# A change to a kernel

A Trainium2 kernel in raw Bass. Each change is traced through the code before it is run; then its result is given, and at the end why.

## The inputs

From the reference program:

~~~python
D_MODEL = 1024
BATCH = 1
SEQ = 512
DEPTH = 2
MLA_HEADS = 8
MLA_NOPE_DIM = 128
MLA_ROPE_DIM = 64
MLA_V_DIM = 128
MLA_Q_RANK = 384
MLA_KV_RANK = 256
ROPE_THETA = 10000.0
SWA_Q_HEADS = 16
SWA_KV_HEADS = 4
SWA_HEAD_DIM = 64
WINDOW = 128
REL_BUCKETS = 32
REL_MAX_DIST = 128
D_FF = 4 * D_MODEL
BLOCK = 128
LN_EPS = 1e-5
RMS_EPS = 1e-6
DEPTH_2 = 1
CONV_W = D_MODEL // 2
N_HEADS = 8
HEAD_DIM = (D_MODEL - CONV_W) // N_HEADS
ATTN_W = N_HEADS * HEAD_DIM
IN_COLS = 3 * CONV_W + 3 * ATTN_W
CONV_K = 3
D_FF_2 = 2816
PLE_DIM = 256
DILATED_PAIRS = ((128, 1), (512, 4), (2048, 16))
EPS = 1e-6
_drawn_inputs = setup_inputs
def setup_inputs(seed=0):
    out = dict(first_inputs(seed))
    for name, value in second_inputs(seed + 1).items():
        if name != "x":
            out[name + "_2"] = value
    return out
def setup_inputs(seed=0):
    import zlib
    import numpy as np
    out = dict(_drawn_inputs(seed))
    spreads = {}
    factors = {'mla_g_q': 8.0,
     'mla_g_kv': 8.0,
     'swa_sinks': 8.0,
     'rel_bias': 3.158,
     'conv_b_2': 8.0,
     'q_norm_g_2': 4.221,
     'k_norm_g_2': 4.064,
     'ffn_conv_b_2': 8.0,
     'g_ple_2': 21.594}
    for name, (base, spread) in spreads.items():
        noise = np.random.default_rng([zlib.crc32(name.encode()), seed]).standard_normal(out[name].shape)
        drawn = base * np.exp(spread * noise) if base else spread * noise
        out[name] = __import__('jax').numpy.asarray(drawn.astype(out[name].dtype))
    for name, factor in factors.items():
        out[name] = (out[name] * factor).astype(out[name].dtype)
    return out
~~~

## The kernel

This version passes the check below. Parts that the changes do not touch are left out, as marked.

~~~python
from contextlib import ExitStack
import numpy as np
import concourse.bass as bass
from concourse import mybir
ALU = mybir.AluOpType
ACT = mybir.ActivationFunctionType
F32 = mybir.dt.float32
F32R = mybir.dt.float32r
P = 128
T = 512
D = 1024
KT = D // P
BANK = 512
SLAB = 2048
# ... lines 15 to 18 left out
HEAD_SCALE = 64.0 ** -0.5
# ... lines 20 to 34 left out
MIX_ATT = 103
PLE_PROJ = 105
FFN_A, FFN_A_DOWN = 106, 118
# ... lines 38 to 40 left out
FF_A, FF_B = 12, 10
# ... lines 42 to 44 left out
SUM_READY = {"mla_q": 1, "mla_kv": 2, "ln": 2, "conv": 19, "ffn": 20, "ple": 21}
# ... lines 46 to 48 left out
X_IN, MLA_O, LN_0, LN_1, SWA_O, LN_2, LN_3, MIX_Y, FFN_X, PLE_X = 0, 8, 16, 32, 48, 56, 72, 88, 96, 104
# ... lines 50 to 55 left out
def place(g):
    if g in THIRDS:
        return 2
    return (g + sum(g > n for n in THIRDS)) % 2
# ... lines 60 to 87 left out
        self.tiles = [list(range(first[i], i + 1)) for i in range(4)]
# ... lines 89 to 106 left out
CAUSAL, BAND = Heads(False), Heads(True)
def program(nc, slabs, x_t, ple_t, vecs, rel_bias, onehot, line_mask, rope, mats, causal, dilated, out):
    ctx = ExitStack()
    with ctx:
# ... lines 111 to 115 left out
        w_hi = [keep(f"w_hi{s}", [P, SLAB], F32R) for s in range(2)]
        w_lo = [keep(f"w_lo{s}", [P, SLAB], F32R) for s in range(2)]
# ... lines 118 to 123 left out
        tmp = keep("tmp", [P, 2, 2, T])
# ... lines 125 to 141 left out
        ps = ctx.enter_context(nc.psum_tensor("ps", [P, 8, BANK], F32))
        floors = [0]
        def part(floor, *specs):
            made = []
            with ExitStack() as shared:
                if floor:
                    floors[0] += 1
                    shared.enter_context(nc.sbuf_tensor(f"floor{floors[0]}", [P, floor], F32))
# ... lines 150 to 184 left out
        p_raw, p_hi, p_lo, mix_part, _ = part(
# ... lines 186 to 190 left out
        h_hi, h_lo, top = part(0, ("h_hi", [P, FF_A, T], F32R), ("h_lo", [P, FF_A, T], F32R))
        gate, gconv, silu, ffh, top = part(
            top, ("gate", [P, 2, T + 2], F32), ("gconv", [P, 2, T], F32), ("silu", [P, 2, T], F32),
            ("ffh", [P, 2, T], F32))
# ... lines 195 to 202 left out
        cast_hi, cast_lo = sem("cast_hi"), sem("cast_lo")
        slab_done = sem("slab_done")
        slab_read = sem("slab_read")
        act_ready = sem("act_ready")
        x_landed = [sem(f"x_landed{i}") for i in range(len(PIECES))]
        x_hi = sem("x_hi")
        const_landed, p_landed = sem("const_landed"), sem("p_landed")
        eps_set, warm_set = sem("eps_set"), sem("warm_set")
        act_link, dve_link = sem("act_link"), sem("dve_link")
        sq_done = sem("sq_done")
        sum_ready, mean_done = sem("sum_ready"), sem("mean_done")
# ... lines 214 to 225 left out
        v_zeroed, u_zeroed = sem("v_zeroed"), sem("u_zeroed")
# ... lines 227 to 230 left out
        ff_step, h_ready = sem("ff_step"), sem("h_ready")
        proj_done, proj_read = sem("proj_done"), sem("proj_read")
        part_done, part_read = sem("part_done"), sem("part_read")
        last_done, last_read = sem("last_done"), sem("last_read")
        p_split, sig_done, out_ready, stored = (sem("p_split"), sem("sig_done"),
                                                          sem("out_ready"), sem("stored"))
        class Attention:
            def __init__(self, name, heads, score_banks, trans_bank, ahead):
                self.h, self.score_banks, self.trans_bank, self.ahead = heads, score_banks, trans_bank, ahead
                self.scored = sem(name + "_scored")
                self.biased = sem(name + "_biased")
# ... lines 242 to 255 left out
        dil = Attention("dil", CAUSAL, [0, 0], 3, 1)
# ... lines 257 to 263 left out
        def head_values(g, e):
            b = banks(g)
            return ps[:, b:b + 2, :].rearrange("p t (x e c) -> p (t x) e c", e=2, c=64)[:, :, e, :]
        assert all(slab_width(g) == SLAB for g in range(SWA_KV, FFN_A_DOWN))
        def banks(g):
            flip = MLA_OUT <= g < MLP0 or g >= MIX_OUT
            return 2 * ((g + flip) % 2)
# ... lines 271 to 278 left out
        def last_bank(n):
            return (banks(PLE_GATE + 3), banks(PLE_GATE + 3) + 1, 4)[n]
        def att_bank(t):
            return (0, 1, 2, 7, 3, 4, 5, 6)[t]
        def out_banks(g):
            return 4 if g - 2 in AFTER_NORM else banks(g)
        block = ctx.enter_context(nc.Block())
        @block.sync
        def _(sp):
# ... lines 288 to 294 left out
                sp.dma_start(dst, src).then_inc(const_landed, 16)
            with sp.Fori(1, SLABS // 2) as n:
                for s in range(2):
                    sp.wait_ge(cast_lo, n * 2 + (s - 1))
                    sp.dma_start(stage[s][:, :], slabs[bass.ds(n * 2 + s, 1)].rearrange("a p w -> p (a w)"))\
                      .then_inc(landed[s], 16)
        @block.gpsimd
        def _(pool):
            nc.gpsimd.memset(tmp[:, 0, 0, 0:3 * P], 0.0).then_inc(warm_set, 1)
            nc.gpsimd.memset(eps[:, 0:1], LN_EPS).then_inc(eps_set, 1)
            nc.gpsimd.memset(eps[:, 1:2], RMS_EPS).then_inc(eps_set, 1)
            pool.wait_ge(slab_done, SWA_KV + 1)
            for v in (sv_hi, sv_lo):
# ... lines 308 to 318 stand in the diff
            links = [0]
            def link(ins):
                links[0] += 1
                ins.then_inc(act_link, 1)
                act.wait_ge(act_link, links[0])
            def cast(g, more=0, width=None):
                if g >= SLABS:
                    return
                s, p, w = g % 2, place(g), width or slab_width(g)
                act.wait_ge(landed[s], 16 * (g // 2 + s) + more * 8)
                if g >= 2:
                    act.wait_ge(slab_done, place_free(g) + more)
                nc.scalar.activation(w_hi[p][:, 0:w], stage[s][:, 0:w], ACT.Copy).then_inc(cast_hi, 1)
# ... lines 332 to 335 left out
            def rstd_copy(name, dst, bank):
                act.wait_ge(spread_done, NORM[name])
                nc.scalar.activation(dst[:, :], ps[:, bank, :], ACT.Copy).then_inc(rstd_ready, 1)
            def load_table(func):
                link(nc.scalar.activation(table_mark[:, :], eps[:, 0:1], func))
            def exps(a, prob, u, sink=None):
                h = a.h
                for k, i in enumerate(h.order):
                    n = 4 * (u % 16) + i
                    act.wait_ge(a.biased, 4 * u + k + 1)
# ... lines 346 to 352 left out
            def turn_hi(a, pt_hi, u):
                for n, w in enumerate(a.h.segments):
# ... lines 355 to 357 left out
                    nc.scalar.activation(pt_hi[:, BANK * n:BANK * n + w], ps[:, a.trans_bank + n, 0:w],
                                         ACT.Copy).then_inc(a.turn_hi, 1)
# ... lines 360 to 362 left out
            load_table(ACT.Copy)
            for p, (a, b) in enumerate(PIECES):
                c = slice(2 * P * a, 2 * P * b)
                act.wait_ge(first_landed[p], 16)
                nc.scalar.activation(w_hi[0][:, c], stage[0][:, c], ACT.Copy)\
                    .then_inc(first_hi if p < len(PIECES) - 1 else cast_hi, 1)
                act.wait_ge(x_landed[p], 16)
                nc.scalar.activation(act_hi[:, a:b, :], y[:, a:b, :], ACT.Copy).then_inc(x_hi, 1)
# ... lines 371 to 377 left out
            for j in range(3):
                g = MLA_IN + j
                b = banks(g)
                act.wait_ge(slab_done, g + 1)
                if j < 2:
                    nc.scalar.activation(c_raw[:, 2 * j:2 * j + 2, :], ps[:, b:b + 2, :], ACT.Copy)
                    nc.scalar.activation(tmp[:, j, :, :], ps[:, b:b + 2, :], ACT.Square).then_inc(c_read, 1)
                else:
                    act.wait_ge(c_split, 1)
                    nc.scalar.activation(rope_raw[:, :], ps[:, b + 1, :], ACT.Copy).then_inc(rope_in, 1)
                    nc.scalar.activation(c_raw[:, 4, :], ps[:, b, :], ACT.Copy)
                    nc.scalar.activation(tmp[:, 0, 0, :], ps[:, b, :], ACT.Square).then_inc(c_read, 1)
                cast(g + 2)
            root("mla", 8)
            for t in range(5):
                act.wait_ge(c_full, t + 1)
                nc.scalar.activation(c_hi[:, t, :], c_raw[:, t, :], ACT.Copy).then_inc(c_split, 1)
            act.wait_ge(rope_out, 1)
            nc.scalar.activation(kr_hi[:, :], rope_cos[:, :], ACT.Copy).then_inc(rope_hi, 1)
            for half in range(2):
                g = MLA_HALF + 4 * half
                for p in range(2):
# ... lines 400 to 409 left out
                    nc.scalar.activation(qr_hi[:, p, :], rope_cos[:, :], ACT.Copy).then_inc(rope_hi, 1)
                for p, dst in ((2, kn_hi), (3, mv_hi)):
                    b = 4 * (p - 2)
                    act.wait_ge(slab_done, g + p + 1)
                    for q in range(2):
                        nc.scalar.activation(dst[:, 2 * q:2 * q + 2, :], ps[:, b + 2 * q:b + 2 * q + 2, :],
                                             ACT.Copy).then_inc(proj_hi, 1)
# ... lines 417 to 419 left out
                def mla_out(u):
                    act.wait_ge(mla.mixed, u + 1)
                    nc.scalar.activation(act_hi[:, u, :], ps[:, 6 + u % 2, :], ACT.Copy).then_inc(mla.out_hi, 1)
# ... lines 423 to 437 left out
            def layer_norm(first, n, gain, beta, last=False):
# ... lines 439 to 441 left out
                nc.scalar.activation(tmp[:, 0, :, :], y[:, 0:2, :], ACT.Square).then_inc(sq_done, 1)
# ... lines 443 to 447 left out
                def squares(h, j):
# ... lines 449 to 520 left out
            nc.scalar.activation(halves(swa_k_hi[:, :, :]), by_halves(banks(g)), ACT.Copy).then_inc(proj_hi, 1)
# ... lines 522 to 538 left out
            def swa_out(t):
                act.wait_ge(swa.out_read, t + 1)
                nc.scalar.activation(o_hi[:, t, :], (stat, rstd)[t % 2][:, :], ACT.Copy).then_inc(swa.out_hi, 1)
# ... lines 542 to 544 left out
            for p in range(8):
                if p == 1:
                    act.wait_ge(swa.biased, 16)
                    load_bias(8, 4, strips_landed)
                elif p == 3:
                    act.wait_ge(swa.biased, 32)
# ... lines 551 to 562 left out
                elif p == 7:
                    act.wait_ge(swa.biased, 64)
# ... lines 565 to 570 left out
                nc.scalar.activation((sum1, sum2)[p % 2][:, :], ps[:, 4, :], ACT.Copy).then_inc(den_copied, 1)
# ... lines 572 to 576 left out
            for p in range(4):
                act.wait_ge(act_ready, LN_3 + 8 + 2 * p + 2)
                if p >= 2:
                    act.wait_ge(mix_sq, p - 1)
                nc.scalar.activation(tmp[:, p % 2, :, :], y[:, 2 * p:2 * p + 2, :], ACT.Square).then_inc(sq_done, 1)
# ... lines 582 to 587 left out
            def conv_squares(i):
                act.wait_ge(conv_done, i + 1)
                nc.scalar.activation(tmp[:, 1, :, :], yc[:, 2 * i:2 * i + 2, :], ACT.Square).then_inc(sq_done, 1)
            conv_squares(0)
            def conv_hi(t):
                act.wait_ge(conv_done, 2 + t + 1)
                nc.scalar.activation(o_hi[:, t, :], yc[:, t, :], ACT.Copy).then_inc(mix_hi, 1)
            def qk_hi(half, p):
                g = (DIL_A, DIL_B)[half]
                dst, raw, scale = ((dq_hi, tmp[:, 0, :, :], HEAD_SCALE), (dk_hi, k_raw, 1.0))[p]
                act.wait_ge(slab_read, g + p + 1)
                nc.scalar.activation(tmp[:, 1, :, :], raw, ACT.Square).then_inc(qk_sq, 1)
# ... lines 600 to 602 left out
                elif half:
                    conv_hi(2)
                if half and p:
                    root("k1", 16)
# ... lines 607 to 613 left out
                nc.scalar.activation(dst[:, :, :], raw, ACT.Copy, scale=scale).then_inc(proj_hi, 1)
            def v_hi(half):
                g = (DIL_A, DIL_B)[half]
                act.wait_ge(slab_read, g + 3)
                nc.scalar.activation(dv_hi[:, :, :], tmp[:, 0, :, :], ACT.Copy).then_inc(proj_hi, 1)
            def dil_out(u):
                r, t = 64 * (u % 2), u // 2
                act.wait_ge(dil.mixed, u + 1)
                nc.scalar.activation(o_hi[r:r + 64, 4 + t, :], ps[r:r + 64, 6, :], ACT.Copy,
                                     scale=vec[r:r + 64, VEC["g_oa"] + t:VEC["g_oa"] + t + 1])\
                    .then_inc(dil.out_hi, 1)
# ... lines 625 to 627 left out
            def dil_head(u):
                if u % 4 < 3:
                    exps(dil, d_prob, u + 1)
# ... lines 631 to 637 left out
            exps(dil, d_prob, 0)
            for u in range(4):
# ... lines 640 to 642 left out
                elif u == 2:
                    cast(DIL_B)
                turn_hi(dil, d_pt_hi, u)
# ... lines 646 to 648 left out
            load_table(ACT.Sqrt)
            conv_squares(1)
            root("conv")
            qk_hi(1, 0)
            qk_hi(1, 1)
            load_table(ACT.Exp)
            conv_hi(3)
            v_hi(1)
            exps(dil, d_prob, 4)
            cast(MIX_OUT + 1)
            for u in range(4, 8):
                dil_head(u)
                turn_hi(dil, d_pt_hi, u)
# ... lines 662 to 677 stand in the diff
            def proj_part(n):
                t, m = PROJ_PARTS[n]
                b = att_bank(t)
                if n < 4:
                    act.wait_ge(proj_done, n + 1)
                else:
                    act.wait_ge(slab_done, PLE_PROJ + 1)
                nc.scalar.activation(proj[:, t:t + m, :], ps[:, b:b + m, :], ACT.Copy)\
# ... lines 686 to 693 stand in the diff
            for n in range(3):
                proj_part(n)
            rms_out(slab_read, MIX_ATT + 2, [6, 7], 3, "g_ffn")
            for n in range(3, 5):
                proj_part(n)
            cast(FFN_A + 1)
            cast(FFN_A + 2)
            root("ffn")
            load_table(ACT.Silu)
            rstd_copy("ffn", rstd, 7)
            for rnd, (first, down, before, count) in enumerate(((FFN_A, FFN_A_DOWN, 0, FF_A),
                                                                (FFN_B, FFN_B_DOWN, FF_A, FF_B))):
                def gated(b, more, tile):
                    act.wait_ge(conv_done, 6 + before + b + 1 + more)
                    nc.scalar.activation(silu[:, b, :], gconv[:, b, :], ACT.Silu).then_inc(silu_done, 1)
                    act.wait_ge(ffh_done, before + b + 1 + more)
                    nc.scalar.activation(h_hi[:, tile, :], ffh[:, b:b + 1, :], ACT.Copy).then_inc(ffh_hi, 1)
# ... lines 711 to 715 left out
                with act.Fori(1 if rnd == 0 else 0, count // 2) as i:
# ... lines 717 to 719 left out
                if rnd == 0:
                    for j in range(8):
                        cast(down + j + 2)
# ... lines 723 to 749 left out
        def _(dve):
# ... lines 751 to 755 left out
            def split(dst, src, hi):
                return nc.vector.tensor_tensor(dst, src, f32(hi), ALU.subtract)
            def split_scaled(dst, src, scale, hi, op=ALU.mult):
                return nc.vector.scalar_tensor_tensor(dst, src, scale, f32(hi), op, ALU.subtract)
            def cast(g, more=0, width=None):
                if g >= SLABS:
                    return
                s, p, w = g % 2, place(g), width or slab_width(g)
                dve.wait_ge(cast_hi, g + 1 + more)
                split(w_lo[p][:, 0:w], stage[s][:, 0:w], w_hi[p][:, 0:w]).then_inc(cast_lo, 1)
# ... lines 766 to 769 left out
            def invert_root(name, width=4, at=0):
                v, s, r, q = (x[:, at:at + width] for x in (tok_v, tok_s, tok_r, tok_q))
                dve.wait_ge(std_ready, NORM[name])
                if name in ("mix", "attn", "ffn", "ple"):
# ... lines 774 to 781 left out
            def bias(a, prob, u, table, floor=None):
# ... lines 783 to 786 left out
                for m, group in enumerate(h.groups):
                    dve.wait_ge(a.scored, scored_before(a, u, m) + 1)
                    for i in group:
                        bank, c = h.place[i]
                        w, n = h.width[i], 4 * (u % 16) + i
                        nc.vector.tensor_tensor_reduce(
                            prob[:, u % 2, h.off[i]:h.off[i] + w], ps[:, at + bank, c:c + w], table(w),
                            -1.0, HUGE if floor is None else floor, ALU.add, ALU.min,
                            negmax[:, n:n + 1]).then_inc(a.biased, 1)
# ... lines 796 to 818 left out
            def sums(tiles, squares, squared, first, last, with_mean):
                for dst, parts, wait in ((sum1, [y[:, t, :] for t in tiles], False), (sum2, squares, True)):
                    if dst is sum1 and not with_mean:
                        continue
                    if wait:
                        dve.wait_ge(sq_done, squared)
                    if first and len(parts) == 2:
                        ins = nc.vector.tensor_tensor(dst[:, :], parts[0], parts[1], ALU.add)
                        parts = []
                    elif first:
                        ins = nc.vector.tensor_copy(dst[:, :], parts[0])
                        parts = []
                    for k, part in enumerate(parts):
                        ins = nc.vector.tensor_tensor(dst[:, :], dst[:, :], part, ALU.add)
                        if k < len(parts) - 1:
                            link(ins)
                    if last:
                        ins.then_inc(sum_ready, 1)
                    else:
                        link(ins)
# ... lines 839 to 848 left out
            def layer_norm(first, n, scaled=False, last=False):
# ... lines 850 to 857 left out
                def add_half(h, j):
# ... lines 859 to 863 left out
                    add(2 * j, c, half_banks(banks(g), h), scaled).then_inc(slab_read if h else half_read, 1)
                def half_sums(h, j):
# ... lines 866 to 872 left out
                    if j == 3:
                        ins.then_inc(sum_ready, 1)
# ... lines 875 to 879 left out
                    if j == 3:
                        ins.then_inc(sum_ready, 1)
# ... lines 882 to 905 left out
                def lo(h, p):
                    c = half_cols(h)
                    dve.wait_ge(norm_hi, 8 * n + 4 * h + p + 1)
                    if last:
                        for t in (2 * p, 2 * p + 1):
                            split_scaled(act_lo[:, t, c], y[:, t, c], col("g_mix", t), act_hi[:, t, c])\
                                .then_inc(act_ready, 1)
                    else:
                        pair_ = slice(2 * p, 2 * p + 2)
                        split(act_lo[:, pair_, c], y[:, pair_, c], act_hi[:, pair_, c]).then_inc(act_ready, 2)
# ... lines 916 to 970 left out
            for p, (a, b) in enumerate(PIECES):
# ... lines 972 to 977 left out
                split(w_lo[0][:, c], stage[0][:, c], w_hi[0][:, c]).then_inc(cast_lo if last else first_lo, 1)
                dve.wait_ge(x_hi, p + 1)
                split(act_lo[:, a:b, :], y[:, a:b, :], act_hi[:, a:b, :]).then_inc(act_ready, b - a)
# ... lines 981 to 1004 left out
            nc.vector.tensor_tensor(sum1[:, :], sum1[:, :], tmp[:, 1, 0, :], ALU.add).then_inc(sum_ready, 1)
            nc.vector.tensor_copy(sum2[:, :], tmp[:, 1, 1, :]).then_inc(slab_read, 1)
# ... lines 1007 to 1009 left out
            nc.vector.tensor_tensor(sum2[:, :], sum2[:, :], tmp[:, 0, 0, :], ALU.add).then_inc(sum_ready, 1)
            nc.vector.tensor_copy(negmax[:, 0:1], tmp[:, 0, 0, 0:1]).then_inc(slab_read, 1)
# ... lines 1012 to 1018 left out
            for t in range(5):
                bank, gain = (4, col("g_q", t)) if t < 3 else (5, col("g_kv", t - 3))
                nc.vector.scalar_tensor_tensor(c_raw[:, t, :], c_raw[:, t, :], gain, ps[:, bank, :],
                                               ALU.mult, ALU.mult).then_inc(c_full, 1)
                if t:
                    dve.wait_ge(c_split, 1 + t)
                    split(c_lo[:, t - 1, :], c_raw[:, t - 1, :], c_hi[:, t - 1, :]).then_inc(c_ready, 1)
            dve.wait_ge(c_split, 6)
            split(c_lo[:, 4, :], c_raw[:, 4, :], c_hi[:, 4, :]).then_inc(c_ready, 1)
# ... lines 1028 to 1030 left out
            split(kr_lo[:, :], rope_cos[:, :], kr_hi[:, :]).then_inc(rope_lo, 1)
            for half in range(2):
                g = MLA_HALF + 4 * half
                for p in range(2):
# ... lines 1035 to 1041 left out
                    split(qr_lo[:, p, :], rope_cos[:, :], qr_hi[:, p, :]).then_inc(rope_lo, 1)
# ... lines 1043 to 1054 left out
                def mla_out(u):
                    dve.wait_ge(mla.out_hi, u + 1)
                    split(act_lo[:, u, :], ps[:, 6 + u % 2, :], act_hi[:, u, :]).then_inc(act_ready, 1)
# ... lines 1058 to 1072 left out
            split(halves(swa_k_lo[:, :, :]), by_halves(banks(g)), halves(swa_k_hi[:, :, :])).then_inc(slab_read, 1)
# ... lines 1074 to 1098 left out
            def swa_out(t):
                dve.wait_ge(swa.out_hi, t + 1)
                split(o_lo[:, t, :], (stat, rstd)[t % 2][:, :], o_hi[:, t, :]).then_inc(act_ready, 1)
# ... lines 1102 to 1175 left out
            def conv_out(t):
# ... lines 1177 to 1179 left out
                split(o_lo[:, t, :], yc[:, t, :], o_hi[:, t, :]).then_inc(act_ready, 1)
            def conv_tile(j):
# ... lines 1182 to 1192 left out
                else:
                    ins.then_inc(part_read, 1)
                    dve.wait_ge(part_read, j // 2 + 1)
# ... lines 1196 to 1201 left out
            def qk_full_out(half, p):
                raw, gain = ((tmp[:, 0, :, :], "qn_g"), (k_raw, "kn_g"))[p]
# ... lines 1204 to 1207 left out
            def qk_lo(half, p):
                hi, lo, raw, scale = ((dq_hi, dq_lo, tmp[:, 0, :, :], HEAD_SCALE), (dk_hi, dk_lo, k_raw, 1.0))[p]
                dve.wait_ge(proj_hi, DIL_HI + 3 * half + p + 1)
                split_scaled(lo[:, :, :], raw, scale, hi[:, :, :]).then_inc(dil_ready, 1)
            def v_out(half):
# ... lines 1213 to 1220 left out
                split(dv_lo[:, :, :], tmp[:, 0, :, :], dv_hi[:, :, :]).then_inc(dil_ready, 1)
# ... lines 1222 to 1224 left out
            def dil_out(u):
                r, t = 64 * (u % 2), u // 2
                dve.wait_ge(sq_done, SQUARED["dil"] + (u >= 4) + u + 1)
                split_scaled(o_lo[r:r + 64, 4 + t, :], ps[r:r + 64, 6, :],
                             vec[r:r + 64, VEC["g_oa"] + t:VEC["g_oa"] + t + 1],
                             o_hi[r:r + 64, 4 + t, :]).then_inc(dil.out_read, 1)
                if u % 2:
# ... lines 1232 to 1238 left out
                    dve.wait_ge(dil.out_read, u + 1)
                    nc.vector.tensor_copy(mark[:, :], sum2[:, 0:1]).then_inc(act_ready, 1)
            def mix_tile(j):
# ... lines 1242 to 1245 left out
                nc.vector.tensor_tensor(y[:, j, :], y[:, j, :], ps[:, 7, :], ALU.add)\
                    .then_inc(slab_read if j % 4 == 3 else part_read, 1)
# ... lines 1248 to 1266 left out
            divide(dil, d_prob, 0)
            conv_tile(1)
            for u in range(4):
# ... lines 1270 to 1273 left out
                elif u == 2:
                    conv_taps(1, 1)
                elif u == 3:
                    link(nc.vector.tensor_tensor(yc[:, 2, :], yc[:, 2, :], conv[:, 0, :], ALU.mult))
                if u < 3:
                    divide(dil, d_prob, u + 1)
                if u:
                    dil_out(u - 1)
                turn_lo(dil, d_pt_hi, d_pt_lo, u)
# ... lines 1283 to 1285 left out
                elif u == 2:
# ... lines 1287 to 1290 left out
            dve.wait_ge(sq_done, SQUARED["dil"] + 5)
            link(nc.vector.tensor_tensor(sum1[:, :], sum1[:, :], tmp[:, 1, 0, :], ALU.add))
            nc.vector.tensor_tensor(sum1[:, :], sum1[:, :], tmp[:, 1, 1, :], ALU.add).then_inc(sum_ready, 1)
# ... lines 1294 to 1306 left out
            dve.wait_ge(dil.turned, 3 * 4)
            qk_out(1, 1)
            conv_out(2)
            mean_squares("k1", 6, 1.0, 16)
            invert_root("k1", 16)
# ... lines 1312 to 1320 left out
            divide(dil, d_prob, 4)
            mix_tile(1)
            cast(MIX_OUT + 1)
            for u in range(4, 8):
                if u < 7:
                    dil_bias(u + 1)
                    mix_tile(2 * (u - 3))
                    divide(dil, d_prob, u + 1)
                if u > 4:
                    dil_out(u - 1)
                turn_lo(dil, d_pt_hi, d_pt_lo, u)
                if u < 7:
                    mix_tile(2 * (u - 3) + 1)
                if u == 5:
                    cast(MIX_ATT)
                elif u == 6:
                    cast(MIX_ATT + 1)
            dil_out(7)
            def rms_out(tiles, n, gain, squared):
                for k, t in enumerate(tiles):
                    dve.wait_ge(mix_hi, n_hi[0] + 1)
                    n_hi[0] += 1
# ... lines 1343 to 1359 stand in the diff
                else:
                    b = att_bank(2 * j)
# ... lines 1362 to 1372 stand in the diff
            cast(FFN_A + 2)
            dve.wait_ge(rstd_ready, RSTD["ffn"])
            dve.wait_ge(u_zeroed, 2)
            for rnd, (first, down, before, count) in enumerate(((FFN_A, FFN_A_DOWN, 0, FF_A),
                                                                (FFN_B, FFN_B_DOWN, FF_A, FF_B))):
                def gated(b, more, tile, tap):
                    at = before + b
                    bank = banks(first + b)
                    dve.wait_ge(slab_done, first + b + 1 + more)
                    nc.vector.tensor_tensor(gate[:, b, 2:T + 2], ps[:, bank, :], rstd[:, :], ALU.mult)\
                        .then_inc(ff_step, 1)
                    nc.vector.tensor_tensor(ffh[:, b, :], ps[:, bank + 1, :], rstd[:, :], ALU.mult)\
                        .then_inc(slab_read, 1)
# ... lines 1386 to 1398 left out
                    split(h_lo[:, tile, :], ffh[:, b:b + 1, :], h_hi[:, tile, :]).then_inc(h_ready, 1)
# ... lines 1400 to 1404 left out
                with dve.Fori(1 if rnd == 0 else 0, count // 2) as i:
                    for b in range(2):
                        gated(b, i * 2, bass.ds(i * 2 + b, 1),
                              lambda name, k: vec[:, bass.ds(i * 2 + (VEC[name] + k * 22 + before + b), 1)])
                        cast(first + b + 2, i * 2, SLAB)
                for j in range(8):
                    g = down + j
                    dve.wait_ge(slab_done, g + 1)
                    nc.vector.tensor_tensor(y[:, j, :], y[:, j, :], ps[:, banks(g), :], ALU.add)\
# ... lines 1414 to 1420 left out
            for j in range(3):
                b = banks(PLE_GATE + j)
# ... lines 1423 to 1441 left out
        def _(pe):
            def product(out, l_hi, l_lo, r_hi, r_lo, start, stop, shared=False):
                mm = nc.tensor.matmul
                mm(out, l_lo, r_hi, start=start, stop=False, skip_group_check=shared)
                mm(out, l_hi, r_hi, start=False, stop=False, skip_group_check=shared)
                return mm(out, l_hi, r_lo, start=False, stop=stop, skip_group_check=shared)
            def gemm(g, outs, kt, hi, lo, ready=None, more=0, free=None, at=0):
                s = place(g)
# ... lines 1450 to 1453 left out
                if g:
                    pe.wait_ge(cast_lo, g + 1 + more)
# ... lines 1456 to 1463 left out
            def plain(g, kt=KT, hi=act_hi, lo=act_lo, ready=None, more=0, n=2, free=None):
                b = out_banks(g)
                gemm(g, [ps[:, b + m, :] for m in range(n)], kt, hi, lo, ready, more, free)
            def act_tiles(gen):
                return lambda k: pe.wait_ge(act_ready, gen + k + 1)
            def half_gemm(g, h, hi, lo, ready=None):
                s, bank, c = place(g), out_banks(g) + h, half_cols(h)
                pe.wait_ge(cast_lo, g + 1)
# ... lines 1472 to 1480 left out
            def values(g, ready=None, tiles=range(4)):
                s, w = place(g), 2 * P
                pe.wait_ge(slab_read, g - 1)
                pe.wait_ge(cast_lo, g + 1)
# ... lines 1485 to 1506 left out
            def between(steps, then=None):
                def ready(k):
# ... lines 1509 to 1513 left out
            def score(a, u, operands, first):
                h, at = a.h, a.score_banks[u % 2]
                for m, group in enumerate(h.groups):
                    v = u - a.ahead
                    if v >= first:
                        read = 4 * v + sum(len(x) for x in h.groups[:m + 1])
                        pe.wait_ge(a.biased, read)
# ... lines 1521 to 1565 left out
            def first_tiles(k):
                piece = [a for a, b in PIECES].index(k) if k in [a for a, b in PIECES] else None
                if piece == len(PIECES) - 1:
                    pe.wait_ge(cast_lo, 1)
                elif piece is not None:
                    pe.wait_ge(first_lo, piece + 1)
                pe.wait_ge(act_ready, X_IN + k + 1)
# ... lines 1573 to 1582 left out
            pe.wait_ge(sum_ready, SUM_READY["mla_q"])
            token_sums(sum1, 4)
            pe.wait_ge(sum_ready, SUM_READY["mla_kv"])
# ... lines 1586 to 1606 left out
            for half in range(2):
                g = MLA_HALF + 4 * half
                if half:
                    pe.wait_ge(mla.biased, 16)
# ... lines 1611 to 1614 left out
                if half:
                    pe.wait_ge(mla.turn_lo, 3 * 4)
                    pe.wait_ge(act_ready, MLA_O + 4)
# ... lines 1618 to 1632 left out
                pe.wait_ge(cast_lo, g + 4)
# ... lines 1634 to 1649 left out
            def half_stats(n, h):
                bank = 5 + 2 * h
                for x, src in enumerate((sum1, sum2)):
                    pe.wait_ge(sum_ready, SUM_READY["ln"] + 4 * n + 2 * h + x + 1)
# ... lines 1654 to 1667 left out
            def before_norm(g, n, hi, lo, ready=None):
                pe.wait_ge(slab_read, g - 1)
                half_gemm(g, 0, hi, lo, ready).then_inc(half_done, 1)
                pe.wait_ge(slab_read, g)
                half_gemm(g + 1, 0, hi, lo).then_inc(half_done, 1)
                pe.wait_ge(half_read, 3 * n + 1)
                half_gemm(g + 2, 0, hi, lo).then_inc(half_done, 1)
                half_gemm(g, 1, hi, lo, between({5: lambda: half_stats(n, 0)})).then_inc(slab_done, 1)
                half_gemm(g + 1, 1, hi, lo, between({2: lambda: half_spread(n, 0)})).then_inc(slab_done, 1)
                pe.wait_ge(slab_read, g + 1)
                half_gemm(g + 2, 1, hi, lo).then_inc(slab_done, 1)
            def norm_tiles(gen, h):
                def ready(k):
                    if k % 2 == 0:
                        pe.wait_ge(act_ready, gen + 8 * h + k + 2)
# ... lines 1683 to 1692 left out
            def mlp(first, n, gen):
                def hidden(g, more):
                    return lambda k: pe.wait_ge(slab_read, g + k // 2 + 1 + more)
# ... lines 1696 to 1710 left out
            pe.wait_ge(mla.biased, 4 * 8)
# ... lines 1712 to 1748 left out
            def q_steps(j, steps):
                g, m = SWA_Q + 1 + j // 2, j % 2
                if 0 in steps:
                    if j >= 2:
                        q_free(j - 1)
                    pe.wait_ge(cast_lo, g + 1)
# ... lines 1755 to 1773 left out
            for p in range(8):
                if p < 7:
                    pe.wait_ge(swa.biased, 4 * (2 * p + 2))
# ... lines 1777 to 1786 left out
                elif p == 5:
                    q_free(5)
                    pe.wait_ge(cast_lo, SWA_OUT + 1)
# ... lines 1790 to 1809 left out
                elif p == 6:
                    pe.wait_ge(swa.biased, 64)
# ... lines 1812 to 1828 left out
            def dil_mix(u):
                if u % 4:
                    pe.wait_ge(dil.out_read, u)
# ... lines 1832 to 1850 left out
            def conv_sums():
                pe.wait_ge(sum_ready, SUM_READY["conv"])
                token_sums(sum1, 7).then_inc(tok_sums, 1)
            def k_sums(half):
                if half:
                    pe.wait_ge(dil.out_read, 4)
                    pe.wait_ge(rstd_ready, RSTD["conv"])
                head_sums(2 * half + 1, 6)
            def conv_steps(j, steps):
                g, m = CONV_B + j // 2, j % 2
                if 0 in steps:
                    if j == 0:
                        pe.wait_ge(qk_full, 2)
                    elif j % 2:
                        pe.wait_ge(part_read, j // 2 + 1)
                    else:
                        pe.wait_ge(slab_read, g)
                    pe.wait_ge(cast_lo, g + 1)
# ... lines 1869 to 1874 left out
            def mix_tile(j):
# ... lines 1876 to 1878 left out
                elif m:
                    pe.wait_ge(part_read, 3 + 3 * (j // 4) + m)
                else:
                    pe.wait_ge(slab_read, g)
                pe.wait_ge(cast_lo, g + 1)
                for k in range(4):
                    if j == 0:
                        pe.wait_ge(act_ready, MIX_Y + 2 + k + 1)
# ... lines 1887 to 1906 left out
            score(dil, 0, dil_operands, 0)
            conv_steps(1, range(8))
            pe.wait_ge(dil_ready, 3)
            for u in range(3):
                score(dil, u + 1, dil_operands, 0)
# ... lines 1912 to 1914 left out
                turn(dil, u, d_prob)
                conv_steps(2 + u, range(4, 8))
            dil_mix(2)
            turn(dil, 3, d_prob)
# ... lines 1919 to 1921 left out
            pe.wait_ge(dil.biased, 16)
            plain(g, ready=between({6: conv_sums}))
            pe.wait_ge(dil.turn_lo, 3 * 4)
            plain(g + 1, ready=between({1: lambda: spread("conv", 7).then_inc(spread_done, 1),
                                        3: lambda: head_sums(2, 4), 6: lambda: head_spread("q1", 4)}))
            values(g + 2, between({1: lambda: k_sums(1), 2: lambda: head_spread("k1", 6)}))
# ... lines 1928 to 1930 left out
            score(dil, 4, dil_operands, 4)
            mix_tile(1)
            pe.wait_ge(dil_ready, 3 + 3)
            for u in range(4, 7):
                score(dil, u + 1, dil_operands, 4)
# ... lines 1936 to 1938 left out
                turn(dil, u, d_prob)
                mix_tile(2 * (u - 3) + 1)
            dil_mix(6)
            turn(dil, 7, d_prob)
            pe.wait_ge(dil.biased, 4 * 8)
            pe.wait_ge(slab_read, MIX_ATT)
            pe.wait_ge(cast_lo, MIX_ATT + 1)
            att_steps(0, range(4), range(2))
            dil_mix(7)
            pe.wait_ge(act_ready, MIX_Y + 7)
            att_steps(0, range(4), (2,))
            pe.wait_ge(mix_sq, 8)
            pe.wait_ge(act_ready, MIX_Y + 8)
# ... lines 1952 to 1955 left out
            pe.wait_ge(dil.turn_lo, 3 * 8)
            pe.wait_ge(cast_lo, MIX_ATT + 2)
# ... lines 1958 to 1960 left out
            s = place(PLE_PROJ)
            pe.wait_ge(cast_lo, PLE_PROJ + 1)
            pe.wait_ge(p_split, 2)
            for n, (t, m) in enumerate(PROJ_PARTS):
                if t in (0, 4):
                    pe.wait_ge(part_read, 10 + t // 4)
                else:
                    pe.wait_ge(slab_read, MIX_ATT + 1 + t // 4)
                for x in range(t, t + m):
                    for k in range(2):
                        c = (k * KT + x) * P
                        last = product(ps[:, att_bank(x), :], w_hi[s][:, c:c + P], w_lo[s][:, c:c + P],
                                       p_hi[:, k, :], p_lo[:, k, :], k == 0, k == 1)
                last.then_inc(proj_done if n < 4 else slab_done, 1)
            for rnd, (first, down, before, count) in enumerate(((FFN_A, FFN_A_DOWN, 0, FF_A),
                                                                (FFN_B, FFN_B_DOWN, FF_A, FF_B))):
                if rnd == 0:
                    pe.wait_ge(proj_read, 4)
                    plain(first, ready=act_tiles(FFN_X))
                    pe.wait_ge(sum_ready, SUM_READY["ffn"])
                    token_sums(sum2, 7).then_inc(tok_sums, 1)
                    plain(first + 1, ready=between({2: lambda: spread("ffn", 7).then_inc(spread_done, 1)}))
# ... lines 1983 to 2002 stand in the diff
                if j == 0:
                    pe.wait_ge(sum_ready, SUM_READY["ple"])
                    token_sums(sum2, 7).then_inc(tok_sums, 1)
            s, g = place(PLE_GATE + 3), PLE_GATE + 3
            pe.wait_ge(slab_read, g - 1)
            pe.wait_ge(cast_lo, g + 1)
            for n, (m, c) in enumerate(LAST_PARTS):
                for k in range(KT):
                    w = (k * 2 + m) * P
                    last = product(ps[:, last_bank(n), 0:c.stop - c.start], w_hi[s][:, w:w + P], w_lo[s][:, w:w + P],
                                   act_hi[:, k, c], act_lo[:, k, c], k == 0, k == KT - 1)
                last.then_inc(last_done, 1)
def rope_table():
# ... lines 2016 to 2030 left out
def dilated_table():
    d = strip_distance()
    count = (d <= 128).astype(int) + (d % 4 == 0) + (d % 16 == 0)
    slopes = np.exp2(-np.arange(1, 9, dtype=np.float32))
    table = np.where((d >= 0) & (count > 0), np.log(np.maximum(count, 1)) - slopes[:, None, None] * d, MASKED)
# ... lines 2036 to 2052 left out
def pack_slabs(a):
# ... lines 2054 to 2077 left out
    zb, zc, zx, zq, zk, zv = np.split(a["w_in_2"][0], 6, 1)
# ... lines 2079 to 2085 left out
    gate, up, down = a["w_gate_2"][0], a["w_up_2"][0], a["w_down_2"][0]
    for before, count in ((0, FF_A), (FF_A, FF_B)):
# ... lines 2088 to 2098 left out
def pack_vectors(a):
    def tiles(v):
        return v.reshape(-1, P).T
    parts = {"g_q": tiles(a["mla_g_q"][0]), "g_kv": tiles(a["mla_g_kv"][0]), "g_mix": tiles(a["g_mix_2"][0]),
             "conv_w": tiles(a["conv_w_2"][0]), "conv_b": tiles(a["conv_b_2"][0]),
             "qn_g": tiles(np.tile(a["q_norm_g_2"][0], 2)), "kn_g": tiles(np.tile(a["k_norm_g_2"][0], 2)),
             "g_oc": tiles(a["g_out_conv_2"][0]), "g_oa": tiles(a["g_out_attn_2"][0]),
             "g_ffn": tiles(a["g_ffn_2"][0]), "fconv_w": tiles(a["ffn_conv_w_2"][0]),
# ... lines 2107 to 2142 left out
~~~

## The check

Each version is built for the chip and then run in the instruction-level simulator with its race detector on. The run must end, and the outputs must be finite and agree with the reference within bounds. A version can fail by a data race, a semaphore race, a deadlock, NaN or inf, wrong values, a read of memory that it has not written, or a refusal by the build. The simulator fills memory that was never written with NaN and refuses most reads of bytes that still belong to an earlier tile. The race detector takes semaphore waits and drains, with what follows from them, as order. Queue order serves between TensorE's matmuls and transposes, except in the row-tile case below; on another engine it does not order a compute instruction's write after an earlier compute instruction's read, whatever the distance. It also counts as data races, when nothing orders them, two engines on one PSUM bank and 32-partition quadrant, reads included; two matmuls from different row tiles of one tiling mode into one bank and quadrant; and two Pool instructions in which different Q7 cores both read or both write the same 16 partitions, the cores being counted from each operand's start partition. A wait on an engine's compute instruction covers its earlier compute instructions. Most reads of SBUF or PSUM bytes last written under another tensor's name are refused, padding included.

## Change 1, to the kernel above

~~~diff
--- before.py
+++ after.py
@@ -308,11 +308,7 @@
                 nc.gpsimd.memset(v[:, :, 64:128].bitcast(F32), 0.0).then_inc(v_zeroed, 1)
             pool.wait_ge(act_ready, LN_3 + 1)
             nc.gpsimd.memset(u_pad[:, :, 0:2], 0.0).then_inc(u_zeroed, 1)
-            pool.wait_ge(p_split, 1)
-            nc.gpsimd.tensor_tensor(p_lo[:, :, :], p_raw[:, :, :], p_hi[:, :, :].bitcast(F32), ALU.subtract)\
-                .then_inc(p_split, 1)
-            pool.wait_ge(p_split, 2)
-            pool.wait_ge(act_ready, FFN_X + 1)
+            pool.wait_ge(sum_ready, SUM_READY["ffn"])
             nc.gpsimd.memset(gate[:, :, 0:2], 0.0).then_inc(u_zeroed, 1)
         @block.scalar
         def _(act):
@@ -662,16 +658,19 @@
                 if u == 5:
                     cast(MIX_ATT)
                 elif u == 6:
+                    act.wait_ge(dil.biased, 4 * 8)
+                    act.dma_start(p_raw[:, :, :], ple_t).then_inc(p_landed, 16)
                     cast(MIX_ATT + 1)
-            act.wait_ge(dil.biased, 4 * 8)
-            act.dma_start(p_raw[:, :, :], ple_t).then_inc(p_landed, 16)
             dil_out(7)
+            act.wait_ge(p_landed, 16)
+            nc.scalar.activation(p_hi[:, :, :], p_raw[:, :, :], ACT.Copy).then_inc(p_split, 1)
             def rms_out(read, count, tiles, n, gain):
                 act.wait_ge(read, count)
                 for t in tiles:
                     nc.scalar.activation(act_hi[:, t, :], y[:, t, :], ACT.Copy, scale=col(gain, t))\
                         .then_inc(mix_hi, 1)
-                nc.scalar.activation(tmp[:, n % 2, 0:len(tiles), :], y[:, tiles[0]:tiles[-1] + 1, :],
+                squares = p_raw if gain == "g_ffn" and n == 3 else tmp[:, n % 2, :, :]
+                nc.scalar.activation(squares[:, 0:len(tiles), :], y[:, tiles[0]:tiles[-1] + 1, :],
                                      ACT.Square).then_inc(sq_done, 1)
             root("attn")
             rstd_copy("attn", stat, 6)
@@ -686,8 +685,6 @@
                     .then_inc(proj_read if n < 4 else slab_read, 1)
             cast(PLE_PROJ)
             rms_out(part_read, 10, [0, 1], 0, "g_ffn")
-            act.wait_ge(p_landed, 16)
-            nc.scalar.activation(p_hi[:, :, :], p_raw[:, :, :], ACT.Copy).then_inc(p_split, 1)
             rms_out(slab_read, MIX_ATT + 1, [2, 3], 1, "g_ffn")
             rms_out(part_read, 11, [4, 5], 2, "g_ffn")
             cast(FFN_A)
@@ -1343,17 +1340,22 @@
                     split_scaled(act_lo[:, t, :], y[:, t, :], col(gain, t), act_hi[:, t, :])\
                         .then_inc(act_ready, 1)
                 last = tiles[-1] == KT - 1
-                sums(tiles, [tmp[:, n % 2, k, :] for k in range(len(tiles))], squared + n + 1, n == 0, last, False)
+                squares = p_raw if gain == "g_ffn" and n == 3 else tmp[:, n % 2, :, :]
+                sums(tiles, [squares[:, k, :] for k in range(len(tiles))], squared + n + 1, n == 0, last, False)
             n_hi = [4]
             mean_squares("attn", 6, 2.0)
             invert_root("attn")
+            dve.wait_ge(p_split, 1)
+            split(p_lo[:, :, :], p_raw[:, :, :], p_hi[:, :, :]).then_inc(p_split, 1)
             dve.wait_ge(rstd_ready, RSTD["attn"])
-            for j in range(4):
+            def att_out(j):
                 g = MIX_ATT + j // 2
                 if j % 2:
                     dve.wait_ge(slab_done, g + 1)
                 else:
                     dve.wait_ge(part_done, 10 + j // 2)
+                if j:
+                    dve.wait_ge(*((part_read, 10 + j // 2) if j % 2 else (slab_read, MIX_ATT + j // 2)))
                 if j == 1:
                     nc.vector.tensor_tensor(mix_part[:, 0, :], ps[:, att_bank(2), :], stat[:, :], ALU.mult)
                     link(nc.vector.tensor_tensor(mix_part[:, 1, :], ps[:, att_bank(3), :], stat[:, :], ALU.mult))
@@ -1362,11 +1364,18 @@
                     link(nc.vector.tensor_tensor(mix_part[:, :, :], ps[:, b:b + 2, :], pair(stat[:, :]), ALU.mult))
                 nc.vector.tensor_tensor(y[:, 2 * j:2 * j + 2, :], y[:, 2 * j:2 * j + 2, :], mix_part[:, :, :],
                                         ALU.add).then_inc(slab_read if j % 2 else part_read, 1)
-                if j == 0:
-                    cast(PLE_PROJ)
-                elif j == 3:
-                    cast(FFN_A)
+            def att_rms(j):
                 rms_out([2 * j, 2 * j + 1], j, "g_ffn", SQUARED["ffn"])
+            att_out(0)
+            att_out(1)
+            cast(PLE_PROJ)
+            att_rms(0)
+            att_out(2)
+            att_out(3)
+            cast(FFN_A)
+            att_rms(1)
+            att_rms(2)
+            att_rms(3)
             cast(FFN_A + 1)
             mean_squares("ffn", 7, 1.0)
             invert_root("ffn")
@@ -1983,20 +1992,10 @@
                 with pe.Fori(1 if rnd == 0 else 0, count // 2) as i:
                     for b in range(2):
                         plain(first + b, more=i * 2)
-                for k0, k1 in ((0, count - 2), (count - 2, count)):
-                    for g in (down, down + 1):
-                        if k0 == 0:
-                            pe.wait_ge(slab_read, g - 1)
-                            pe.wait_ge(cast_lo, g + 1)
-                        for k in range(k0, k1):
-                            pe.wait_ge(h_ready, before + k + 1)
-                            last = product(ps[:, banks(g), :], w_hi[place(g)][:, k * P:(k + 1) * P],
-                                           w_lo[place(g)][:, k * P:(k + 1) * P], h_hi[:, k, :], h_lo[:, k, :],
-                                           k == 0, k == count - 1)
-                        if k0:
-                            last.then_inc(slab_done, 1)
-                for j in range(2, 8):
-                    plain(down + j, kt=count, hi=h_hi, lo=h_lo, n=1)
+                for j in range(8):
+                    def hidden(k):
+                        pe.wait_ge(h_ready, before + k + 1)
+                    plain(down + j, kt=count, hi=h_hi, lo=h_lo, ready=hidden if j == 0 else None, n=1)
             for j in range(3):
                 steps = between({2: lambda: spread("ple", 7).then_inc(spread_done, 1)} if j == 1 else {})
                 plain(PLE_GATE + j, ready=act_tiles(PLE_X) if j == 0 else steps)
~~~

### Trace

1. The hunks in order.
 - Pool: loses the p_lo subtraction and the waits p_split 1, p_split 2 and act_ready FFN_X+1. The gate[:, :, 0:2] memset now waits sum_ready 20.
 - ScalarE, dil loop: the p_raw DMA moves into u == 6. The p_hi cast moves behind dil_out(7).
 - ScalarE rms_out: for g_ffn with n == 3 the squares go to p_raw instead of tmp[:, 1]. The old p_hi cast site is removed.
 - VectorE: makes p_lo, splits the j loop into att_out and att_rms, adds waits on part_read and slab_read, and reads p_raw squares at n == 3.
 - TensorE: the interleaved first two down slabs become plain() calls, with h_ready waits for j == 0.

2. Can the earlier DMA overwrite something live? At u = 6 dil_head runs `exps(dil, d_prob, u + 1)`, that is unit 7, whose waits are `a.biased` 4*7+k+1 = 29 to 32. The added line `act.wait_ge(dil.biased, 4 * 8)` then asks for 32, so every bias reduction of the last unit has finished before issue. Any strip table under p_raw is therefore free. The lost distance is dil_head(7) and turn_hi(7): formerly ScalarE had passed the wait for unit 7's transpose. That would matter only if p_raw shares bytes with d_prob. The placement lines (186 to 190 and the dil part) are left out. The retained wait names only the bias reads, and the printed lines show no such overlap.

3. Can the earlier p_hi cast hit live dil operands? dil_out(7) contains `act.wait_ge(dil.mixed, u + 1)`, so 8. The last product has completed, and with it the transposes, turn_lo, scores and bias that feed it. p_landed 16 comes from a single DMA, and full completion is awaited. The cast reads bytes written under p_raw's name. ScalarE waits here before root("attn"), but the DMA depends on nothing later, so no cycle forms.

4. p_lo on VectorE: `dve.wait_ge(p_split, 1)`, then `split(p_lo..., p_raw..., p_hi...)` increments to 2. TensorE still has `pe.wait_ge(p_split, 2)`. The two increments are ordered by the wait on 1, so no semaphore race exists. The operands are [P, 2, T] SBUF tensors on VectorE, both inputs starting at partition 0: legal and in one quadrant. p_lo's bytes are claimed after invert_root("attn"), whose std_ready wait sits behind earlier dil work.

5. The att_out waits, run by hand.
 - j = 0: part_done 10, then y tiles 0 and 1, part_read becomes 10.
 - j = 1: slab_done 104, then part_read 10; slab_read becomes 104.
 - j = 2: part_done 11, then slab_read 104; part_read becomes 11.
 - j = 3: slab_done 105, then part_read 11; slab_read becomes 105.
 These agree with TensorE's `part_read, 10 + t // 4` and `slab_read, MIX_ATT + 1 + t // 4`. mix_part is rewritten on each trip. Does a VectorE write follow a VectorE read with nothing between? The wait on the preceding add's increment orders exactly that read before the next multiply. Those waits replace the order that the interposed rms work used to give.

6. tmp reuse under the new order: att_out(0), att_out(1), att_rms(0), att_out(2), att_out(3), att_rms(1), (2), (3).
 - ScalarE n = 0 waits part_read 10 and n = 1 waits slab_read 104; both follow the attn sums on VectorE.
 - n = 2 overwrites tmp[:, 0] after part_read 11. att_out(2) follows att_rms(0), whose sums read the n = 0 squares, and a wait on a VectorE instruction covers its earlier ones.
 - n = 3 on tmp[:, 1] would have been open, since slab_read 105 now comes before att_rms(1). The new code writes p_raw there, so the conflict does not arise.

7. Is p_raw free at n = 3? Its readers are ScalarE's p_hi cast and VectorE's p_lo split. ScalarE waits slab_read 105, from att_out(3), which is later than the split, and the split itself waited for the cast through p_split. Both reads are ordered before the Square, including ScalarE's own, which queue order would not have covered. sums waits sq_done squared+4 before reading p_raw[:, k, :]. Both sides use the same condition, so other gains keep tmp.

8. The gate memset may share bytes with p_raw or mix_part. `pool.wait_ge(sum_ready, SUM_READY["ffn"])` is 20, which the last sum at n = 3 gives (conv is 19, ple 21). The p_raw square reads have then ended, and so have all mix_part uses. Is the dropped p_split 2 covered? Yes: the VectorE split precedes the sum. VectorE's later writes into gate, gconv or ffh come after its rstd_ready wait for ffn, which descends from that sum through TensorE and ScalarE, so its own p_raw reads are ordered too. u_zeroed still reaches 2.

9. Does the new order form a cycle? att_out(1) waits on slab 103's second half and att_out(3) on slab 104. TensorE finishes these before the projection loop, and the eight att_bank values are distinct, so nothing printed makes them wait for att_rms. cast(PLE_PROJ) on VectorE needs cast_hi from ScalarE, which issues that cast before its n = 0 work. cast(FFN_A) on VectorE needs ScalarE past n = 1 and n = 2, which need slab_read 104 and part_read 11, both already given. ScalarE then does proj_part 0 to 2; TensorE needs cast_lo 106, p_split 2, part_read 11 and slab_read 105, all supplied without att_rms(1). att_rms(3) needs the final ScalarE squares, reached afterwards. No loop.

10. The mix_hi count: ScalarE still casts tiles 0 to 7 in order and VectorE consumes n_hi in order from 4. `n_hi = [4]` is set before the first call. Values match.

11. The down slabs: `plain(..., kt=count, ready=hidden if j == 0 else None, n=1)`. For round 0, k = 0 waits h_ready 1, k = 11 waits 12; round 1 runs 13 to 22. Later j are covered by j = 0's waits in the TensorE queue. Weight columns k*P and the n=1 output are what j = 2 to 7 already used. cast_lo g+1 is printed in gemm; the bank-free wait sits in left-out lines 1450 to 1453, and `free` defaults to None. `hidden` reads `before` when called, within the same round.

12. The riskiest new access is the n = 3 Square into p_raw, followed by the gate memset. It is closed by `slab_read, MIX_ATT + 2` on one side and `sum_ready, SUM_READY["ffn"]` on the other. What remains open is unseen placement: proj or d_prob against p_raw. No printed line shows a fault, so the forecast is that the version passes.

Verdict before the run: it passes the check (chance of passing: 82 in 100).

### Result

The version passed the check. It also gave the right result on a Trainium2 chip.

## Why change 1 passed

A near version failed with a data race:

~~~text
RaceCondition: Single-core race (core 0)
WRITE(p_raw) without proper synchronization with prior op WRITE(gate) which is Pool instruction #11, but this WRITE is only synchronized with Pool instructions through #10.
Prior Instruction I-102 :  PL Memset wait:S[act_ready]>=97 out=[dt.float32@gate_set:[[1028, 128], [514, 2], [1, 2]]] mode=Const constant=0  update:S[u_zeroed]++1
Current Instruction I-1588 : ACT Activation out=[dt.float32@p_raw_set:[[1024, 128], [1, 1024]]] in=[dt.float32@y_set+3072:[[4096, 128], [1, 1024]], 0, 1, 0] func=ActivationFunctionType.Square  update:S[sq_done]++1
~~~

From that version to this one:

~~~diff
--- before.py
+++ after.py
@@ -309,6 +309,5 @@
             pool.wait_ge(act_ready, LN_3 + 1)
             nc.gpsimd.memset(u_pad[:, :, 0:2], 0.0).then_inc(u_zeroed, 1)
-            pool.wait_ge(p_split, 2)
-            pool.wait_ge(act_ready, FFN_X + 1)
+            pool.wait_ge(sum_ready, SUM_READY["ffn"])
             nc.gpsimd.memset(gate[:, :, 0:2], 0.0).then_inc(u_zeroed, 1)
         @block.scalar
~~~

The easiest place to break was the gate memset against the `n == 3` squares. The near version's message shows that `gate` and `p_raw` share bytes: WRITE(p_raw) by I-1588, the ACT Square, is unordered with I-102, the Pool memset of `gate[:, :, 0:2]`.

There Pool waited only for `p_split` 2 and `act_ready` 97 (`FFN_X + 1`). The first `g_ffn` split in `att_rms(0)` supplies 97. The Square waits `slab_read` 105 instead, and no printed wait ties it to the memset, so the two writes were unordered. If the zeros land first, as their earlier release makes likely, the squares overwrite them and the later convolution reads the wrong padding (consequence not run).

This version waits `pool.wait_ge(sum_ready, SUM_READY["ffn"])`, that is 20. The last `sums` gives it with `ins.then_inc(sum_ready, 1)`, after `dve.wait_ge(sq_done, squared)`. So the Square has written and VectorE has read `p_raw` before the zeros are laid. VectorE's later use of gate waits `dve.wait_ge(u_zeroed, 2)`.

The deciding rule, that overlapping writes on different engines need a semaphore order, comes from the check and the message. The Trainium skill's architecture page likewise calls unsynchronised concurrent access a real hazard.

The trace in hindsight. Step 8 decided it, with step 7: it asked whether the memset may share bytes with `p_raw` and closed that with `sum_ready` 20. The recount agrees: ln leaves 18, conv 19, ffn 20. The near message confirms the overlap that step 8 treated as possible.

Steps 2, 4 and 11 leaned on left-out lines: the placement of `p_raw` against `d_prob`, the bytes of `p_lo`, and the bank waits inside `gemm`. The simulator pass settles those for the simulator's check. The chip run shows a right result only and does not prove the absence of a race.

To carry over. When squares or other scratch move into a reused buffer, check every later write to tensors that may share its bytes, including a small padding memset on another engine, and require its wait to follow the last read of the scratch.
